# A change to a kernel

A Trainium2 kernel in raw Bass. Each change is traced through the code before it is run; then its result is given, and at the end why.

## The inputs

From the reference program:

~~~python
D_MODEL = 1024
BATCH = 1
SEQ = 256
DEPTH = 1
DEC_BATCH = 8
DEC_SEQ = 1
PAST_LEN = 2048
PAGE_SIZE = 128
N_META = 16
D_RNN = D_MODEL
N_GATE_BLOCKS = 16
GATE_BW = D_RNN // N_GATE_BLOCKS
CONV_W = 4
LRU_C = 8.0
N_HEADS = 16
HEAD_DIM = 64
N_KV = 2
GROUP = N_HEADS // N_KV
D_ATTN = N_HEADS * HEAD_DIM
D_KV = N_KV * HEAD_DIM
WINDOW = 128
BLOCK = 128
OFF_Q = D_RNN
OFF_K = OFF_Q + D_ATTN
OFF_V = OFF_K + D_KV
OFF_GR = OFF_V + D_KV
OFF_GA = OFF_GR + D_RNN
D_IN = OFF_GA + D_ATTN
D_MIX = D_RNN + D_ATTN
N_EXPERTS = 32
TOP_K = 4
D_FF = D_MODEL
SWIGLU_LIMIT = 7.0
SWIGLU_ALPHA = 1.702
MOE_BLOCK = 128
EPS = 1e-6
kernel_name = "hawk_swa_sink_moe_step"
_drawn_inputs = setup_inputs
def setup_inputs(seed: int = 0) -> dict:
    key = jax.random.key(seed)
    ks = jax.random.split(key, 28)
    f32 = jnp.float32
    def nrm(k, shape, scale):
        return jax.random.normal(k, shape, f32) * scale
    w_buf = min(WINDOW, PAST_LEN)
    a0 = jax.random.uniform(ks[15], (DEPTH, D_RNN), f32, 0.9, 0.999)
    return {
        "x_prompt": nrm(ks[0], (BATCH, SEQ, D_MODEL), 1.0),
        "x_sample": nrm(ks[1], (DEC_BATCH, DEC_SEQ, D_MODEL), 1.0),
        "cache_k": nrm(ks[2], (DEPTH, DEC_BATCH, w_buf, N_KV, HEAD_DIM), 1.0),
        "cache_v": nrm(ks[3], (DEPTH, DEC_BATCH, w_buf, N_KV, HEAD_DIM), 1.0),
        "state_conv": nrm(ks[4], (DEPTH, DEC_BATCH, CONV_W - 1, D_RNN), 1.0),
        "state_h": nrm(ks[5], (DEPTH, DEC_BATCH, D_RNN), 0.5),
        "meta_tokens": nrm(ks[6], (N_META, D_MODEL), 1.0),
        "norm_mix": 1.0 + nrm(ks[7], (DEPTH, D_MODEL), 0.02),
        "w_in": nrm(ks[8], (DEPTH, D_MODEL, D_IN), D_MODEL ** -0.5),
        "conv_w": nrm(ks[9], (DEPTH, CONV_W, D_RNN), CONV_W ** -0.5),
        "conv_b": nrm(ks[10], (DEPTH, D_RNN), 0.01),
        "w_rg": nrm(ks[11], (DEPTH, N_GATE_BLOCKS, GATE_BW, GATE_BW), GATE_BW ** -0.5),
        "b_rg": nrm(ks[12], (DEPTH, D_RNN), 0.01),
        "w_ig": nrm(ks[13], (DEPTH, N_GATE_BLOCKS, GATE_BW, GATE_BW), GATE_BW ** -0.5),
        "b_ig": nrm(ks[14], (DEPTH, D_RNN), 0.01),
        "lru_lambda": jnp.log(a0) - jnp.log1p(-a0),
        "attn_sinks": nrm(ks[16], (DEPTH, N_HEADS), 0.5),
        "w_out": nrm(ks[17], (DEPTH, D_MIX, D_MODEL), D_MIX ** -0.5),
        "norm_ffn": 1.0 + nrm(ks[18], (DEPTH, D_MODEL), 0.02),
        "w_router": nrm(ks[19], (DEPTH, D_MODEL, N_EXPERTS), D_MODEL ** -0.5),
        "b_router": nrm(ks[20], (DEPTH, N_EXPERTS), 0.01),
        "w_up": nrm(ks[21], (DEPTH, N_EXPERTS, D_MODEL, 2 * D_FF), D_MODEL ** -0.5),
        "b_up": nrm(ks[22], (DEPTH, N_EXPERTS, 2 * D_FF), 0.01),
        "w_down": nrm(ks[23], (DEPTH, N_EXPERTS, D_FF, D_MODEL), D_FF ** -0.5),
        "b_down": nrm(ks[24], (DEPTH, N_EXPERTS, D_MODEL), 0.01),
        "norm_final": 1.0 + nrm(ks[25], (D_MODEL,), 0.02),
    }
def setup_inputs(seed=0):
    import zlib
    import numpy as np
    out = dict(_drawn_inputs(seed))
    spreads = {}
    factors = {'b_rg': 25.01, 'b_ig': 12.166, 'b_up': 8.0, 'b_down': 8.0, 'norm_final': 7.877}
    for name, (base, spread) in spreads.items():
        noise = np.random.default_rng([zlib.crc32(name.encode()), seed]).standard_normal(out[name].shape)
        drawn = base * np.exp(spread * noise) if base else spread * noise
        out[name] = __import__('jax').numpy.asarray(drawn.astype(out[name].dtype))
    for name, factor in factors.items():
        out[name] = (out[name] * factor).astype(out[name].dtype)
    return out
~~~

## The kernel

This version passes the check below. Parts that the changes do not touch are left out, as marked.

~~~python
from collections import namedtuple
from contextlib import ExitStack
import numpy as np
import concourse.bass as bass
from concourse import mybir
F32 = mybir.dt.float32
BF16 = mybir.dt.bfloat16
I32 = mybir.dt.int32
U32 = mybir.dt.uint32
ALU = mybir.AluOpType
ACT = mybir.ActivationFunctionType
AX = mybir.AxisListType
P = 128
D = 1024
KB = D // P
SEQ, N_META, B_S = 256, 16, 8
L = SEQ + N_META
T = L + B_S
TAIL = T - 2 * P
TAIL_P = L - 2 * P
TILES = ((0, P), (P, P), (2 * P, TAIL))
CONV_W = 4
PAD = CONV_W - 1
N_HEADS, HEAD, N_KV = 16, 64, 2
GROUP = N_HEADS // N_KV
WINDOW = 128
OFF_Q, OFF_K = D, 2 * D
OFF_GR = OFF_K + 2 * N_KV * HEAD
OFF_GA = OFF_GR + D
E_N, TOP_K = 32, 4
LIMIT, ALPHA = 7.0, 1.702
EPS = 1e-6
LRU_C = 8.0
SLOPES = [2.0 ** (-8.0 * (h + 1) / N_HEADS) for h in range(N_HEADS)]
CAP = 64
PAIRS = E_N // 2
ROUNDS = -(-T // CAP)
NB = 512
RING = 16
EXTRA = 2
SLOT = 2048
UP_SLOTS = 2 * KB
PAIR_SLOTS = UP_SLOTS + KB
HALF = RING // 2
COLS = 256
W_IN_ORDER = ([OFF_K] + [COLS * i for i in range(4)] + [OFF_GR + COLS * i for i in range(4)]
              + [OFF_Q + COLS * i for i in range(4)] + [OFF_GA + COLS * i for i in range(4)])
N_WIN, N_WOUT = len(W_IN_ORDER), D * 2 // P // 2
TRUNK = N_WIN + N_WOUT
BLK_XR, BLK_GR, BLK_Q, BLK_GA = 2, 2 + KB, 2 + 2 * KB, 2 + 3 * KB
C_ID, C_IOTA = 0, P
C_KEEP = P + CAP * ROUNDS
C_DQ = C_KEEP
C_D2 = C_DQ + 3 * P
KEYS2 = L - P
C_DD = C_D2 + KEYS2
C_TRI = C_DD + P
C_SEL = C_TRI + P
C_SL2 = C_SEL + E_N
C_SLD = C_SL2 + N_KV
C_OH2 = C_SLD + 1
C_OHD = C_OH2 + N_KV * N_HEADS
C_END = C_OHD + N_HEADS
MASKED = -1e30
# ... lines 65 to 69 left out
    def distances(dist):
        return np.where((dist >= 0) & (dist < WINDOW), -dist, MASKED)
# ... lines 72 to 85 left out
def expert_load(i):
    return (i % 2, i // 2) if i < UP_SLOTS else ((i - UP_SLOTS) % 2, (i - UP_SLOTS) // 2)
def ring_place(n, start=False):
    m = n if start and n < RING else n - EXTRA
    slot = m % RING + HALF if m % RING < HALF else (m % RING + N_WIN) % HALF
    before = 0 if slot >= HALF else len(range(slot, TRUNK, HALF))
    return slot, m // RING, before
SEMS = """
x_loaded0 x_loaded1 x_loaded2 consts_loaded tables_loaded rows_loaded state_loaded wgate_loaded keys_loaded bias_loaded
extra_full0 extra_full1 fnorm_loaded router_loaded cache_loaded newkv_loaded zeroed consts_set squares tile_out
wr_scaled first_gather first_ready root rstd_ready xhat_ready h_tr h_evac_a h_evac_v proj_done
proj_evac xr_ready kv_tr kvtok_ready kd_tr kd_ready conv_step conv_ready sp_in sp_exp
sp_step gate_done gate_evac conv_staged kc_ready decay_ready tanh_ready ix_ready var_ready
mult_ready drive_ready rnn_gated bias_step score_done biased rowmax negmax sink_exp exp_done denom rden p_scaled
pt_done pt_evac_a pt_evac_v pv_done pv_evac qd_ready dsc_done dsc_ready dst_done
q2_ready q2_done d_p_tr d_p_ready q2_p_tr q2_p_ready d_pv_done d_pv_ready q2_pv_done q2_pv_ready sinkcol_step
x_biased x_negmax x_sink_exp x_exp x_scaled ga_sig attn_gated wout_used h_staged tail_moved x2_ready
h2_ready h2_tr h2_evac logits_done negtop top_exp selb_ready rank_done flag_ready cast_ready gather_oh weight_oh
gather_done xt_ready up_done glu_ready lin_ready sig_ready gated_ready y_ready ytr_done yt_ready gwt_tr
gwt_ready down_done yd_ready combine_done added tail_copied tail_added ring_used window_stored convout_stored
hout_stored y_final stored router_step lru_step x_step
""".split()
def program(nc, c_in, vec_cols, state_cols, key_cols, x_prompt, x_sample, cache_k, cache_v, state_conv, meta_tokens, w_in,
            w_rg, w_ig, attn_sinks, w_out, norm_ffn, w_router, b_router, w_up, b_up,
            w_down, b_down, norm_final,
            y_prompt, y_sample, new_k_p, new_v_p, new_k_s, new_v_s, new_conv_s, conv_cols, h_cols):
    ctx = ExitStack()
    with ctx:
        def sb(name, shape, dt=F32):
            return ctx.enter_context(nc.sbuf_tensor(name, shape, dt))
        s = namedtuple("Semaphores", SEMS)(*[ctx.enter_context(nc.semaphore(n)) for n in SEMS])
        ring_full = [ctx.enter_context(nc.semaphore(f"ring_full{i}")) for i in range(RING)]
        bank = [ctx.enter_context(nc.psum_tensor(f"bank{i}", [P, NB], F32)) for i in range(8)]
        ring = sb("ring", [P, RING, SLOT])
        x_tok = sb("x_tok", [P, 3, D])
        h_tok = sb("h_tok", [P, 3, D])
# ... lines 122 to 130 left out
        vec = sb("vec", [P, 80])
        NRM, CW, CB, BR, BI, LAM, NFF = 0, 8, 40, 48, 56, 64, 72
        decay = sb("decay", [P, 2 * KB])
        h0 = sb("h0", [P, KB, B_S])
        sinks = sb("sinks", [P, N_HEADS])
        stat = sb("stat", [P, 16])
        eps = sb("eps", [P, 1])
        rank_m = sb("rank_m", [P, 3, E_N])
        wts = sb("wts", [P, 3, E_N])
        flag = sb("flag", [1, 1], I32)
        snk = sb("snk", [P, 4])
        conv_out = sb("conv_out", [P, KB, PAD + B_S])
        h_out = sb("h_out", [P, KB, 1 + B_S])
        area = sb("area", [P, (nc.sbuf_usable_end - nc.sbuf_base) // 4 // 8 * 8 - 8])
        used = [0]
        def at(base, shape, dt=F32, parts=P):
            size = int(np.prod(shape)) * (2 if dt == BF16 else 4) // 4
            v = area[0:parts, base:base + size]
            used[0] = max(used[0], base + size)
            if dt != F32:
                v = v.bitcast(dt)
            if len(shape) == 2:
                v = v.rearrange("p (a b) -> p a b", a=shape[0])
            elif len(shape) == 3:
                v = v.rearrange("p (a b c) -> p a b c", a=shape[0], b=shape[1])
            return v, base + size
# ... lines 157 to 174 left out
        bias_in, _ = at(0, [1, 3 * D])
# ... lines 176 to 185 left out
        eq, o = at(o, [3 * TOP_K, E_N])
        eqw, o = at(o, [3 * TOP_K, E_N])
        sel, o = at(o, [3, E_N])
        selb, o = at(o, [3, E_N], BF16)
        cnt, o = at(o, [1, 4])
        tail3, o = at(o, [3, D // 4])
        assert o <= 2 * KB * T + 2048
        ntop, tsum = ntop[:, 0, :], tsum[:, 0, :]
        o = 2 * KB * T + 2048
        g_oh, o = at(o, [3, P])
        gw0, o = at(o, [3, P])
        gw1, o = at(o, [3, P])
        xe, o = at(o, [KB, P])
        gw_t, o = at(o, [1, T])
        glu, o = at(o, [2, COLS])
        lin, o = at(o, [2, COLS])
        sig, o = at(o, [2, COLS])
        extra0, o = at(o, [1, SLOT])
        extra1, _ = at(2 * KB * T, [1, SLOT])
        extra = (extra0[:, 0, :], extra1[:, 0, :])
        o = 0
        y_e, o = at(o, [1, D])
        y_t, o = at(o, [KB, P])
        yd, o = at(o, [1, D])
        y_e, yd, gw_t = y_e[:, 0, :], yd[:, 0, :], gw_t[:, 0, :]
        tail_sb, o = at(o, [1, NB])
        tail_sb = tail_sb[:, 0, :]
        gw = (gw0, gw1)
        upper = ring[:, HALF:RING, :].rearrange("p a b -> p (a b)")
        o = 0
        def up(n, words=T):
            nonlocal o
            v = upper[:, o:o + n * words].rearrange("p (a b) -> p a b", a=n)
            o += n * words
            return v
# ... lines 221 to 232 left out
        def rows(t):
            return TILES[t][1]
        def msk(lo, n):
            return masks[:, lo - C_KEEP:lo - C_KEEP + n]
        def h2_bank(t, half):
            return bank[((5, 6), (0, 1), (7, 4))[t][half]][:, 0:4 * rows(t)]
        lg_bank = (bank[5], bank[6], bank[7])
        BY_END = (2, 0, 1)
        QUART = D // 4
        LAST_ORDER = (0, 2, 4, 1, 3)
        def combined_bank(unit, last):
            return bank[(0, 1, 2, 3, 6)[unit] if last else 6 + unit % 2]
        block = ctx.enter_context(nc.Block())
        @block.sync
        def _(eng):
            eng.dma_start(vec[:, :], vec_cols).then_inc(s.rows_loaded, 16)
            eng.dma_start(x_tok[0:N_META, 0, :], meta_tokens).then_inc(s.x_loaded0, 16)
            eng.dma_start(x_tok[N_META:P, 0, :], x_prompt[0, 0:P - N_META, :]).then_inc(s.x_loaded0, 16)
            eng.dma_start(x_tok[:, 1, :], x_prompt[0, P - N_META:2 * P - N_META, :]).then_inc(s.x_loaded1, 16)
            eng.dma_start(x_tok[0:TAIL_P, 2, :], x_prompt[0, 2 * P - N_META:SEQ, :]).then_inc(s.x_loaded2, 16)
            eng.dma_start(x_tok[TAIL_P:TAIL, 2, :], x_sample.rearrange("b o d -> (b o) d")).then_inc(s.x_loaded2, 16)
            for n in range(TRUNK):
                if n == HALF:
# ... lines 256 to 293 left out
            def expert_dma(expert, i, dst, full):
                part = expert_load(i)[1]
                if i < UP_SLOTS:
                    eng.dma_start(dst, wup_v[expert, part]).then_inc(full, 16)
                else:
                    eng.dma_start(dst.rearrange("p (j c) -> p j c", j=2), wdn_v[expert, part]).then_inc(full, 16)
# ... lines 300 to 336 left out
            for step, t in enumerate(BY_END):
                eng.wait_ge(s.y_final, step + 1)
                if t == 0:
                    eng.dma_start(y_prompt[0, 0:P - N_META, :], h_tok[N_META:P, 0, :]).then_inc(s.stored, 16)
                elif t == 1:
                    for half, cols in enumerate((slice(0, NB), slice(NB, D))):
                        eng.wait_ge(s.y_final, step + half + 1)
                        eng.dma_start(y_prompt[0, P - N_META:2 * P - N_META, cols], h_tok[:, 1, cols]).then_inc(s.stored, 16)
                else:
                    eng.dma_start(y_prompt[0, 2 * P - N_META:SEQ, :], h_tok[0:TAIL_P, 2, :]).then_inc(s.stored, 16)
                    eng.dma_start(y_sample.rearrange("b o d -> (b o) d"), h_tok[TAIL_P:TAIL, 2, :]).then_inc(s.stored, 16)
            eng.wait_ge(s.stored, 16 * (8 + 3 + 5))
            eng.wait_ge(s.window_stored, 32)
# ... lines 350 to 352 left out
        def _(eng):
            eng.memset(ones[:, :], 1.0).then_inc(s.zeroed, 1)
            eng.memset(xr[:, :, 0:PAD], 0.0).then_inc(s.zeroed, 1)
            eng.memset(q2z[:, :, :], 0.0).then_inc(s.zeroed, 1)
            eng.memset(qdz[:, :, :], 0.0).then_inc(s.zeroed, 1)
            eng.wait_ge(s.h_tr, KB)
            eng.memset(h_tok[:, 0:2, :], 0.0).then_inc(s.zeroed, 1)
            eng.wait_ge(s.bias_loaded, 16 * 6)
            eng.tensor_copy(bias_parts[:, :], bias_in[:, :]).then_inc(s.bias_step, 1)
            for part in range(1, 3):
                r = slice(0, E_N * (3 - part))
                eng.wait_ge(s.bias_step, 2 * part - 1)
                eng.tensor_tensor(bias_in[r, :], bias_in[r, :], bias_parts[r, :], ALU.subtract).then_inc(s.bias_step, 1)
                eng.wait_ge(s.bias_step, 2 * part)
                eng.tensor_copy(bias_parts[r, :], bias_in[r, :]).then_inc(s.bias_step, 1)
            eng.wait_ge(s.bias_step, 5)
            for j in range(KB):
                eng.wait_ge(s.gate_evac, 2 * j + 2)
                eng.wait_ge(s.ix_ready, j)
                eng.tensor_tensor(b_t[:, j, :], b_t[:, j, :], xc[:, j, :], ALU.mult).then_inc(s.ix_ready, 1)
            eng.wait_ge(s.xr_ready, KB)
            eng.tensor_copy(conv_out[:, :, :], xr[:, :, L:PAD + T]).then_inc(s.conv_staged, 1)
            eng.wait_ge(s.ix_ready, KB)
            eng.wait_ge(s.lru_step, 2 * KB + 3)
            eng.tensor_copy(h_out[:, :, :], xc[:, :, L - 1:T]).then_inc(s.h_staged, 1)
            eng.tensor_tensor(m_t[:, 0:KB, :], g_r[:, :, :], xc[:, :, :], ALU.mult).then_inc(s.rnn_gated, 1)
        @block.scalar
        def _(eng):
            act = eng.activation
            eng.wait_ge(s.consts_set, 2)
            act(stat[:, 12:13], eps[:, :], ACT.Sqrt)
            eng.dma_start(keep[:, :], c_in[:, 0:C_KEEP]).then_inc(s.consts_loaded, 16)
            for t in range(3):
                eng.wait_ge((s.x_loaded0, s.x_loaded1, s.x_loaded2)[t], 32 if t != 1 else 16)
                act(h_tok[0:rows(t), t, :], x_tok[0:rows(t), t, :], ACT.Square, accum_out=stat[0:rows(t), t:t + 1])\
                    .then_inc(s.squares, 1)
                eng.wait_ge(s.squares, t + 1)
                act(stat[0:rows(t), 6 + t:7 + t], stat[0:rows(t), t:t + 1], ACT.Sqrt, bias=eps[0:rows(t), :],
                    scale=1.0 / D).then_inc(s.root, 1)
            eng.wait_ge(s.rows_loaded, 16)
            for j in range(0, KB, 2):
                eng.wait_ge(s.h_tr, j + 1)
                act(h_t[:, j, :], bank[j][:, 0:T], ACT.Copy, scale=vec[:, NRM + j:NRM + j + 1]).then_inc(s.h_evac_a, 1)
            eng.wait_ge(s.sp_in, 1)
            act(sm[:, 8:16], sm[:, 0:8], ACT.Exp).then_inc(s.sp_exp, 1)
            def evac(n, dst, **kw):
                eng.wait_ge(s.proj_done, n + 1)
                return act(dst, bank[n % 2][:, 0:T], kw.pop("func", ACT.Copy), **kw)
# ... lines 401 to 403 left out
            for j in range(KB):
# ... lines 405 to 407 left out
                if j == 2:
                    for kv in range(N_KV):
                        eng.wait_ge(s.kd_tr, kv + 1)
                        act(kd[:, kv, :], bank[6 + kv][:, 0:T], ACT.Copy).then_inc(s.kd_ready, 1)
            for j in range(KB):
                evac(BLK_GR + j, g_r[:, j, :], func=ACT.Sigmoid).then_inc(s.proj_evac, 1)
# ... lines 414 to 423 left out
            def attention_exp(j):
                for p in range(2):
                    col = 16 * (j % 2) + 8 * p
                    h = 2 * j + p
                    eng.wait_ge(s.negmax, h + 1)
                    act(sm[:, col + 4:col + 6], sm[:, col + 2:col + 4], ACT.Exp, bias=sinks[:, h:h + 1])\
                        .then_inc(s.sink_exp, 1)
                    buf = probs[:, 2 * (j % 2) + p, :]
                    for i, (lo, hi) in enumerate(((0, P), (P, 3 * P))):
                        act(buf[:, lo:hi], buf[:, lo:hi], ACT.Exp, bias=sm[:, col + 2 + i:col + 3 + i],
                            accum_out=sm[:, col + i:col + i + 1]).then_inc(s.exp_done, 1)
            def extra_exp(n, buf, width):
                col = 32 + 6 * n
                eng.wait_ge(s.x_negmax, n + 1)
                act(sm[:, col + 2:col + 3], sm[:, col + 1:col + 2], ACT.Exp, bias=snk[:, n:n + 1])\
                    .then_inc(s.x_sink_exp, 1)
                act(buf[:, 0:width], buf[:, 0:width], ACT.Exp, bias=sm[:, col + 1:col + 2],
                    accum_out=sm[:, col:col + 1]).then_inc(s.x_exp, 1)
            for st in range(2 * KB):
# ... lines 443 to 462 left out
                if st % 2 == 1:
                    if st >= 3:
                        eng.wait_ge(s.pt_done, 2 * (st // 2 - 1) + 1)
                        if st >= 5:
                            eng.wait_ge(s.pv_done, st // 2 - 1)
                        act(pt[:, 0, :], bank[6][:, 0:3 * P], ACT.Copy).then_inc(s.pt_evac_a, 1)
                    attention_exp(st // 2)
                if st >= 4 and st % 2 == 0:
                    jj = (st - 4) // 2
                    eng.wait_ge(s.pv_done, jj + 1)
                    act(m_t[:, KB + jj, 0:2 * P], bank[5][:, 0:2 * P], ACT.Copy).then_inc(s.pv_evac, 1)
                if st == 9:
                    extra_exp(0, p_2[:, 0, :], KEYS2)
# ... lines 476 to 478 left out
                if st == 13:
# ... lines 480 to 484 left out
                    eng.wait_ge(s.d_p_tr, 1)
                    act(pt_d[:, :], bank[4][:, 0:P], ACT.Copy).then_inc(s.d_p_ready, 1)
                if st == 14:
                    eng.wait_ge(s.d_pv_done, 1)
# ... lines 489 to 494 left out
            eng.wait_ge(s.pv_done, KB - 1)
            act(m_t[:, 2 * KB - 2, 0:2 * P], bank[5][:, 0:2 * P], ACT.Copy).then_inc(s.pv_evac, 1)
            eng.wait_ge(s.pt_done, 2 * (KB - 1) + 1)
            act(pt[:, 0, :], bank[6][:, 0:3 * P], ACT.Copy).then_inc(s.pt_evac_a, 1)
            eng.wait_ge(s.pv_done, KB)
            act(m_t[:, 2 * KB - 1, 0:2 * P], bank[5][:, 0:2 * P], ACT.Copy).then_inc(s.pv_evac, 1)
            eng.wait_ge(s.proj_evac, 2 + 4 * KB)
            for half in range(2):
                r = slice(4 * half, 4 * half + 4)
                act(g_a[:, r, :], g_a[:, r, :], ACT.Sigmoid).then_inc(s.ga_sig, 1)
            act(stat[:, 13:14], eps[:, :], ACT.Sqrt)
            eng.wait_ge(s.h_staged, 1)
            eng.dma_start(h_cols, h_out[:, :, :]).then_inc(s.hout_stored, 16)
            def h2_copies(t, step):
                n = rows(t)
                for half in range(2):
                    eng.wait_ge(s.h2_tr, 2 * step + half + 1)
                    act(h2_t[:, 4 * half:4 * half + 4, P * t:P * t + n],
                        h2_bank(t, half).rearrange("p (j c) -> p j c", j=4), ACT.Copy).then_inc(s.h2_evac, 1)
            eng.wait_ge(s.window_stored, 32)
            for step, t in enumerate(BY_END):
                n = rows(t)
                if t == 2:
                    eng.wait_ge(s.tile_out, 1)
                    for c in range(1, 4):
                        act(tail3[0:n, c - 1, :], bank[4][32 * c:32 * c + n, 0:QUART], ACT.Copy).then_inc(s.tail_moved, 1)
                elif t == 1:
                    h2_copies(2, 0)
                    h2_copies(0, 1)
                eng.wait_ge(s.x2_ready, 2 * step + 2)
                act(h_tok[0:n, t, :], x_tok[0:n, t, :], ACT.Square, accum_out=stat[0:n, t:t + 1]).then_inc(s.squares, 1)
                eng.wait_ge(s.squares, 3 + step + 1)
                act(stat[0:n, 6 + t:7 + t], stat[0:n, t:t + 1], ACT.Sqrt, bias=eps[0:n, :], scale=1.0 / D)\
                    .then_inc(s.root, 1)
            h2_copies(1, 2)
            for step, t in enumerate(BY_END):
                n = rows(t)
                eng.wait_ge(s.negtop, step + 1)
                act(tw[0:n, t, :], top[0:n, t, 0:TOP_K], ACT.Exp, bias=ntop[0:n, t:t + 1],
                    accum_out=tsum[0:n, t:t + 1]).then_inc(s.top_exp, 1)
            def yd_copy(q):
                eng.wait_ge(s.combine_done, 5 * q)
                for c in range(2):
                    if c == 0:
                        eng.wait_ge(s.down_done, q + 1)
                    else:
                        eng.wait_ge(s.ring_used, PAIR_SLOTS * q + PAIR_SLOTS)
                    act(yd[:, NB * c:NB * (c + 1)], bank[4 + c][:, :], ACT.Copy).then_inc(s.yd_ready, 1)
            def sigmoid(q, n):
                eng.wait_ge(s.glu_ready, 4 * q + (n + 1))
                if n < 2:
                    eng.wait_ge(s.y_ready, 4 * q)
                else:
                    eng.wait_ge(s.y_ready, 4 * q + (n - 1))
                act(sig[:, n % 2, :], glu[:, n % 2, :], ACT.Sigmoid, scale=ALPHA).then_inc(s.sig_ready, 1)
            def xe_copy(q, half):
                eng.wait_ge(s.gather_done, 2 * q + (half + 1))
                act(xe[:, 4 * half:4 * half + 4, :].rearrange("p a b -> p (a b)"), bank[6 + half][:, :], ACT.Copy)\
                    .then_inc(s.xt_ready, 1)
            def gwt_copy(q):
                eng.wait_ge(s.gwt_tr, q + 1)
                eng.wait_ge(s.combine_done, 5 * q)
                act(gw_t[:, :], bank[4][:, 0:T], ACT.Copy).then_inc(s.gwt_ready, 1)
            def yt_copy(q):
                for half in range(2):
                    eng.wait_ge(s.ytr_done, 2 * q + (half + 1))
                    act(y_t[:, 4 * half:4 * half + 4, :].rearrange("p a b -> p (a b)"), bank[6 + half][:, :], ACT.Copy)\
                        .then_inc(s.yt_ready, 1)
            def pair(q, gather_next):
                sigmoid(q, 0)
                sigmoid(q, 1)
                if gather_next:
                    xe_copy(q + 1, 0)
                sigmoid(q, 2)
                sigmoid(q, 3)
                if gather_next:
                    xe_copy(q + 1, 1)
                gwt_copy(q)
                yt_copy(q)
                yd_copy(q)
            eng.wait_ge(s.first_gather, 1)
            act(xe[:, 0:2, :].rearrange("p a b -> p (a b)"), bank[6][:, 0:2 * P], ACT.Copy).then_inc(s.first_ready, 1)
            eng.wait_ge(s.gather_done, 1)
            act(xe[:, 2:4, :].rearrange("p a b -> p (a b)"), bank[6][:, 2 * P:4 * P], ACT.Copy).then_inc(s.xt_ready, 1)
            xe_copy(0, 1)
            pair(0, True)
# ... lines 581 to 607 left out
        def _(eng):
            mm = eng.matmul
            def keep_warm(n, b):
                for _ in range(n):
                    mm(b[:, :], ones[:, :], ones[:, 0:1].to_broadcast([P, NB]), start=True, stop=True)
# ... lines 613 to 621 left out
            def scores(j):
                eng.wait_ge(s.proj_evac, BLK_Q + j + 1)
                eng.wait_ge(s.kd_ready, 2)
                eng.wait_ge(s.biased, 2 * j)
                kv = j // 4
                for lo, n in ((0, P), (P, 2 * P)):
                    for p in range(2):
                        h = slice(64 * p, 64 * p + 64)
                        m = mm(bank[2 + p][:, lo:lo + n], q_t[h, j, lo:lo + P], kd[h, kv, 0:n], start=True, stop=True)
                m.then_inc(s.score_done, 1)
            def p_transposes(j):
                eng.wait_ge(s.pt_evac_a, j)
                eng.wait_ge(s.pt_evac_v, j)
                for p in range(2):
                    eng.wait_ge(s.p_scaled, 2 * (2 * j + p) + 2)
                    for c in range(3):
                        tr = eng.transpose(bank[6 + p][:, P * c:P * (c + 1)], probs[:, 2 * (j % 2) + p, P * c:P * (c + 1)],
                                           ident)
                    tr.then_inc(s.pt_done, 1)
            def pv(j):
                eng.wait_ge(s.pt_evac_a, j + 1)
                eng.wait_ge(s.pt_evac_v, j + 1)
                eng.wait_ge(s.pv_evac, j)
                v = slice(64 * (j // 4), 64 * (j // 4) + 64)
                for p in range(2):
                    mm(bank[5][64 * p:64 * p + 64, 0:2 * P], vt[:, 0, v], pt[:, p, 0:2 * P], start=True, stop=False)
                for p in range(2):
                    m = mm(bank[5][64 * p:64 * p + 64, P:2 * P], vt[:, 1, v], pt[:, p, 2 * P:3 * P], start=False, stop=True)
                m.then_inc(s.pv_done, 1)
            def after_kv():
                eng.wait_ge(s.proj_evac, 2)
                for i in range(2):
                    for t, (lo, n) in enumerate(TILES):
                        tr = eng.transpose(bank[6 + i][0:n, P * t:P * (t + 1)], kv_t[:, i, lo:lo + n], ident)
                    tr.then_inc(s.kv_tr, 1)
            def keys_major():
                eng.wait_ge(s.kvtok_ready, 6)
                for kv in range(N_KV):
                    for t, (lo, n) in enumerate(TILES):
                        tr = eng.transpose(bank[6 + kv][:, lo:lo + n], kt4[0:n, t, P * kv:P * (kv + 1)], ident[0:n, 0:n])
                    tr.then_inc(s.kd_tr, 1)
            def gates(j):
                eng.wait_ge(s.conv_ready, j + 1)
                eng.wait_ge(s.wgate_loaded, 64)
                for g in range(2):
                    if j:
                        eng.wait_ge(s.gate_evac, 2 * j - 1 + g)
                    mm(bank[4 + g][:, 0:T], wblk[:, g, j, :], xc[:, j, :], start=True, stop=True).then_inc(s.gate_done, 1)
            def sample_scores():
                eng.wait_ge(s.qd_ready, 4)
                eng.wait_ge(s.kc_ready, 1)
                qd = qdz.rearrange("p k (g b) -> p k g b", g=GROUP)
                for b in range(B_S):
                    m = mm(bank[4][:, N_HEADS * b:N_HEADS * (b + 1)], kc_t[:, b, :], qd[:, :, :, b], start=True, stop=True)
                m.then_inc(s.dsc_done, 1)
            def last_scores():
                eng.wait_ge(s.q2_ready, 4)
                eng.wait_ge(s.pv_evac, 3)
                for kv in range(N_KV):
                    m = mm(bank[5][:, KEYS2 * kv:KEYS2 * (kv + 1)], q2z[:, kv, :], kd[:, kv, P:L], start=True, stop=True)
                m.then_inc(s.q2_done, 1)
            def sample_rows():
                eng.wait_ge(s.dsc_ready, 1)
                eng.transpose(bank[4][:, 0:P], s_t, ident).then_inc(s.dst_done, 1)
            def sample_p():
                eng.wait_ge(s.x_scaled, 3)
                eng.transpose(bank[4][:, 0:P], p_d, ident).then_inc(s.d_p_tr, 1)
            def last_p():
                eng.wait_ge(s.pv_evac, 5)
                for kv in range(N_KV):
                    eng.transpose(bank[5][:, P * kv:P * (kv + 1)], p_2[:, kv, 0:P], ident)
                for kv in range(N_KV):
                    tr = eng.transpose(bank[5][0:TAIL_P, P * (2 + kv):P * (3 + kv)], p_2[:, kv, P:KEYS2], ident)
                tr.then_inc(s.q2_p_tr, 1)
            def sample_pv():
                eng.wait_ge(s.d_p_ready, 1)
                eng.wait_ge(s.newkv_loaded, 16)
                out = bank[4][:, 0:KB * B_S].rearrange("p (j b) -> p j b", j=KB)
                pr = pt_d.rearrange("p (b k i r) -> p b k i r", b=B_S, k=N_KV, r=2)
                for b in range(B_S):
                    for kv in range(N_KV):
                        for p in range(2):
                            m = mm(out[64 * p:64 * p + 64, 4 * kv:4 * kv + 4, b], vc[:, b, HEAD * kv:HEAD * (kv + 1)],
                                   pr[:, b, kv, :, p], start=True, stop=True)
                m.then_inc(s.d_pv_done, 1)
            def last_pv():
                eng.wait_ge(s.q2_p_ready, 2)
                eng.wait_ge(s.d_pv_ready, 1)
                for kv in range(N_KV):
                    v = slice(HEAD * kv, HEAD * (kv + 1))
                    for p in range(2):
                        o, r = slice(64 * p, 64 * p + 64), slice(64 * p, 64 * p + 64)
                        mm(bank[4][o, 64 * kv:64 * kv + 64], vt[:, 1, v], pt_2[:, kv, r], start=True, stop=False)
                        m = mm(bank[4][o, 64 * kv:64 * kv + 64], vt[0:TAIL_P, 2, v], pt_2[0:TAIL_P, 2 + kv, r],
                               start=False, stop=True)
                m.then_inc(s.q2_pv_done, 1)
# ... lines 718 to 761 left out
            def out_product(g, t):
                lo, rn = TILES[t]
                w = ring[:, (N_WIN + g) % HALF, :].rearrange("p (j c) -> p j c", j=2)
                for j in range(2):
                    k = 2 * g + j
                    for c in range(4 if t == 2 else 2):
                        out = bank[4][32 * c:32 * c + rn, 0:QUART] if t == 2 else bank[2 * t + c][:, :]
                        n = QUART if t == 2 else NB
                        m = mm(out, m_t[:, k, lo:lo + rn], w[:, j, n * c:n * (c + 1)], start=(k == 0),
                               stop=(k == 2 * KB - 1), tile_position=(0, 32 * c) if t == 2 else None)
                return m
            def h2_transposes(t, step):
                n = rows(t)
                eng.wait_ge(s.x2_ready, 2 * step + 2)
                for half in range(2):
                    for i in range(4):
                        j = 4 * half + i
                        tr = eng.transpose(h2_bank(t, half)[:, n * i:n * (i + 1)], x_tok[0:n, t, P * j:P * (j + 1)],
                                           ident[0:n, 0:n])
                    tr.then_inc(s.h2_tr, 1)
            def logits(t, step):
                lo, n = TILES[t]
                eng.wait_ge(s.h2_evac, 2 * step + 2)
                for k in range(KB):
                    m = mm(lg_bank[t][0:n, 0:E_N], h2_t[:, k, lo:lo + n], wr[:, k, :],
                           start=(k == 0), stop=(k == KB - 1))
                m.then_inc(s.logits_done, 1)
            for g in range(N_WOUT // 2):
                n = N_WIN + g
# ... lines 791 to 803 left out
            for step, t in enumerate(BY_END):
# ... lines 805 to 817 left out
                if step < 2:
                    m.then_inc(s.tile_out, 1)
            eng.wait_ge(s.wr_scaled, 1)
            logits(2, 0)
# ... lines 822 to 824 left out
            keep_warm(7, bank[2])
            eng.wait_ge(s.selb_ready, 1)
            eng.wait_ge(s.cast_ready, 2)
            eng.wait_ge(s.zeroed, 1)
            for t in range(3):
                for t2 in range(t + 1):
                    mm(bank[3][:, E_N * t:E_N * (t + 1)], tri[:, :] if t2 == t else ones[:, :], selb[:, t2, :],
                       start=(t2 == 0), stop=(t2 == t))
            for t in range(3):
                m = mm(bank[3][0:1, 3 * E_N:4 * E_N], ones[:, 0:1], selb[:, t, :], start=(t == 0), stop=(t == 2))
            m.then_inc(s.rank_done, 1)
            keep_warm(7, bank[2])
            def gather(q, combined, blocks):
                eng.wait_ge(s.gather_oh, q + 1)
                if combined is not None:
                    eng.wait_ge(s.added, 5 * combined)
                for j in blocks:
                    for t, (lo, n) in enumerate(TILES):
                        m = mm(bank[6 + j // 4][:, P * (j % 4):P * (j % 4 + 1)], h_tok[0:n, t, P * j:P * (j + 1)],
                               g_oh[0:n, t, :], start=(t == 0), stop=(t == 2))
                return m
            def gather_all(q, combined):
                for half in range(2):
                    gather(q, combined, range(4 * half, 4 * half + 4)).then_inc(s.gather_done, 1)
            def combine(q, unit, last=False):
                if unit == 0:
                    eng.wait_ge(s.gwt_ready, q + 1)
                    eng.wait_ge(s.yd_ready, 2 * q + (1 if last else 2))
                elif unit == 4 and last:
# ... lines 854 to 865 left out
            def full(u, i, it):
                n = PAIR_SLOTS * u + i
                start = isinstance(it, int) and it == 0
                if start and RING <= n < RING + EXTRA:
                    eng.wait_ge((s.extra_full0, s.extra_full1)[n - RING], 16)
                    return extra[n - RING]
                slot, turn, before = ring_place(n, start)
                eng.wait_ge(ring_full[slot], 48 * it + 16 * (turn + before + 1))
                return ring[:, slot, :]
            def pair(q, u, it, pq, pipelined, first=False, last=False):
                chosen = pick[:, bass.ds(2 * pq, 2), :].rearrange("p e c -> p (e c)")
                if first:
                    gather(q, None, (0, 1)).then_inc(s.first_gather, 1)
                    eng.wait_ge(s.flag_ready, 1)
                else:
                    eng.wait_ge(s.y_ready, 4 * q)
# ... lines 882 to 967 left out
        def _(eng):
# ... lines 969 to 982 left out
            def stepper(sem):
                done = 0
                def step(ins):
                    nonlocal done
                    ins.then_inc(sem, 1)
                    done += 1
                    eng.wait_ge(sem, done)
                return step
# ... lines 991 to 1088 left out
            def pt_copy(j):
                eng.wait_ge(s.pt_done, 2 * j + 2)
                eng.wait_ge(s.pv_done, j)
                eng.tensor_copy(pt[:, 1, :], bank[7][:, 0:3 * P]).then_inc(s.pt_evac_v, 1)
            def extra_bias(n, buf, width, dist, slope, scores):
                col = 32 + 6 * n
                eng.scalar_tensor_tensor(out=buf, in0=dist, scalar=slope, in1=scores, op0=ALU.mult, op1=ALU.add)\
                   .then_inc(s.x_biased, 1)
                eng.wait_ge(s.x_biased, n + 1)
                eng.tensor_reduce(sm[:, col + 1:col + 2], buf, AX.X, ALU.max).then_inc(s.x_step, 1)
                eng.wait_ge(s.x_step, (1, 2, 7)[n])
                eng.tensor_scalar(sm[:, col + 1:col + 2], sm[:, col + 1:col + 2], snk[:, n:n + 1], -1.0,
                                  ALU.max, ALU.mult).then_inc(s.x_negmax, 1)
            def extra_sum(n, buf):
                col = 32 + 6 * n
                eng.wait_ge(s.x_exp, n + 1)
                eng.wait_ge(s.x_sink_exp, n + 1)
                eng.tensor_tensor(sm[:, col + 2:col + 3], sm[:, col + 2:col + 3], sm[:, col:col + 1], ALU.add)\
                   .then_inc(s.x_step, 1)
                eng.wait_ge(s.x_step, (3, 5, 8)[n])
                eng.reciprocal(sm[:, col + 3:col + 4], sm[:, col + 2:col + 3]).then_inc(s.x_step, 1)
                eng.wait_ge(s.x_step, (4, 6, 9)[n])
                eng.tensor_scalar(buf, buf, sm[:, col + 3:col + 4], None, ALU.mult).then_inc(s.x_scaled, 1)
# ... lines 1112 to 1180 left out
            def residual(t, step):
                n = rows(t)
                if step < 2:
                    eng.wait_ge(s.tile_out, step + 1)
                else:
                    eng.wait_ge(s.wout_used, N_WOUT)
# ... lines 1187 to 1193 left out
                        cols = slice(NB * c, NB * (c + 1))
                        src = bank[2 * t + c][0:n, :]
                    x = x_tok[0:n, t, cols]
                    eng.tensor_tensor(x, x, src, ALU.add).then_inc(s.x2_ready, 1)
            def normalise(t, step):
                n = rows(t)
                eng.wait_ge(s.root, 3 + step + 1)
                eng.reciprocal(stat[0:n, 9 + t:10 + t], stat[0:n, 6 + t:7 + t]).then_inc(s.rstd_ready, 1)
                eng.wait_ge(s.rstd_ready, 3 + step + 1)
                eng.scalar_tensor_tensor(out=h_tok[0:n, t, :], in0=x_tok[0:n, t, :], scalar=stat[0:n, 9 + t:10 + t],
                                         in1=norm_b[0:n, :], op0=ALU.mult, op1=ALU.mult).then_inc(s.h2_ready, 1)
            eng.wait_ge(s.router_loaded, 48)
            eng.tensor_tensor(wr[:, :, :], wr[:, :, :], vec[:, NFF:NFF + KB].unsqueeze(2).to_broadcast([P, KB, E_N]),
                              ALU.mult).then_inc(s.wr_scaled, 1)
            for step, t in enumerate(BY_END):
                residual(t, step)
                normalise(t, step)
            for step, t in enumerate(BY_END):
                n = rows(t)
                eng.wait_ge(s.logits_done, step + 1)
                router_step(eng.scalar_tensor_tensor(out=lg[0:n, t, :], in0=lg_bank[t][0:n, 0:E_N],
                                                     scalar=stat[0:n, 9 + t:10 + t], in1=br[0:n, :],
                                                     op0=ALU.mult, op1=ALU.add))
                router_step(eng.max(top[0:n, t, :], lg[0:n, t, :]))
                eng.tensor_scalar(ntop[0:n, t:t + 1], top[0:n, t, 0:1], -1.0, None, ALU.mult).then_inc(s.negtop, 1)
                router_step(eng.max_index(topi[0:n, t, :], top[0:n, t, :], lg[0:n, t, :]))
                router_step(eng.tensor_copy(topf[0:n, t, :], topi[0:n, t, 0:TOP_K]))
            flat = [P, 3 * TOP_K, E_N]
            router_step(eng.tensor_tensor(eq[:, :, :], iota[:, 0:E_N].unsqueeze(1).to_broadcast(flat),
                                          topf.rearrange("p t k -> p (t k)").unsqueeze(2).to_broadcast(flat),
                                          ALU.is_equal))
            router_step(eng.tensor_reduce(sel[:, :, :], eq.rearrange("p (t k) e -> p t e k", t=3), AX.X, ALU.add))
            eng.tensor_copy(selb[:, :, :], sel[:, :, :]).then_inc(s.selb_ready, 1)
            eng.wait_ge(s.rank_done, 1)
            router_step(eng.scalar_tensor_tensor(out=rank_m[:, :, :], in0=bank[3][:, 0:3 * E_N]
                                                 .rearrange("p (t e) -> p t e", t=3), scalar=1.0, in1=sel[:, :, :],
                                                 op0=ALU.add, op1=ALU.mult))
            router_step(eng.tensor_scalar(rank_m[:, :, :], rank_m[:, :, :], -1.0, None, ALU.add))
            shape = [P, 3, 2, CAP]
            view = "p t (e c) -> p t e c"
            def gather_hots(q, pq, slots):
                rk = rank_m[:, :, bass.ds(2 * pq, 2)].unsqueeze(3).to_broadcast(shape)
                eng.wait_ge(s.gather_done, 2 * q)
                eng.wait_ge(s.weight_oh, q)
                eng.tensor_tensor(g_oh.rearrange(view, e=2), slots.unsqueeze(1).unsqueeze(1).to_broadcast(shape), rk,
                                  ALU.is_equal).then_inc(s.gather_oh, 1)
            def weight_hots(q, u, pq, reused):
                wt = wts[:, :, bass.ds(2 * pq, 2)].unsqueeze(3).to_broadcast(shape)
                eng.wait_ge(s.gather_oh, q + 1)
                if reused:
                    eng.wait_ge(s.gwt_tr, q - 1)
                eng.tensor_tensor(gw[u].rearrange(view, e=2), g_oh.rearrange(view, e=2), wt, ALU.mult)\
                   .then_inc(s.weight_oh, 1)
            def one_hots(q, u, pq, slots, reused):
                gather_hots(q, pq, slots)
                weight_hots(q, u, pq, reused)
            def add(q, last=False):
                eng.wait_ge(s.added, 5 * q)
                eng.wait_ge(s.tail_added, q)
                for step, unit in enumerate(LAST_ORDER if last else range(5)):
# ... lines 1254 to 1258 left out
                    else:
                        eng.tensor_copy(tail_sb[0:TAIL, :], b[64:64 + TAIL, :]).then_inc(s.tail_copied, 1)
                        x = x_tok[0:TAIL, 2, 0:NB]
                        eng.tensor_tensor(x, x, b[0:TAIL, :], ALU.add).then_inc(s.added, 1)
                        eng.wait_ge(s.tail_copied, q + 1)
                        x = x_tok[0:TAIL, 2, NB:D]
                        eng.tensor_tensor(x, x, tail_sb[0:TAIL, :], ALU.add).then_inc(s.tail_added, 1)
            def gating(q):
                def clamp(n):
# ... lines 1268 to 1279 left out
                def finish(n):
                    eng.wait_ge(s.gated_ready, 4 * q + (n + 1))
                    eng.wait_ge(s.sig_ready, 4 * q + (n + 1))
                    if n == 0:
                        eng.wait_ge(s.ytr_done, 2 * q)
                    eng.tensor_tensor(y_e[:, COLS * n:COLS * (n + 1)], lin[:, n % 2, :], sig[:, n % 2, :], ALU.mult)\
                       .then_inc(s.y_ready, 1)
# ... lines 1287 to 1340 left out
INPUTS = ["x_prompt", "x_sample", "cache_k", "cache_v", "state_conv", "meta_tokens", "w_in", "w_rg", "w_ig", "attn_sinks",
          "w_out", "norm_ffn", "w_router", "b_router", "w_up", "b_up", "w_down", "b_down", "norm_final"]
OUTPUTS = [("y_prompt", (1, SEQ, D)), ("y_sample", (B_S, 1, D)),
# ... lines 1344 to 1346 left out
def columns(rows):
    return rows.reshape(rows.shape[0], KB, P).transpose(2, 1, 0)
def kernel(**inputs):
# ... lines 1350 to 1361 left out
    args = [nc.dram_tensor(n, a.shape, mybir.dt.from_np(a.dtype), kind="ExternalInput").ap() for n, a in arrays.items()]
    args += [nc.dram_tensor("out_" + n, shape, F32, kind="ExternalOutput").ap() for n, shape in OUTPUTS]
# ... lines 1364 to 1372 left out
~~~

## The check

Each version is built for the chip and then run in the instruction-level simulator with its race detector on. The run must end, and the outputs must be finite and agree with the reference within bounds. A version can fail by a data race, a semaphore race, a deadlock, NaN or inf, wrong values, a read of memory that it has not written, or a refusal by the build. The simulator fills memory that was never written with NaN and refuses most reads of bytes that still belong to an earlier tile.

## Change 1, to the kernel above

~~~diff
--- before.py
+++ after.py
@@ -100,7 +100,7 @@
 pt_done pt_evac_a pt_evac_v pv_done pv_evac qd_ready dsc_done dsc_ready dst_done
 q2_ready q2_done d_p_tr d_p_ready q2_p_tr q2_p_ready d_pv_done d_pv_ready q2_pv_done q2_pv_ready sinkcol_step
 x_biased x_negmax x_sink_exp x_exp x_scaled ga_sig attn_gated wout_used h_staged tail_moved x2_ready
-h2_ready h2_tr h2_evac logits_done negtop top_exp selb_ready rank_done flag_ready cast_ready gather_oh weight_oh
+h2_ready split_copy split_sub tail_spread tail_clear h2_tr h2_evac logits_done negtop top_exp selb_ready rank_done flag_ready cast_ready gather_oh weight_oh
 gather_done xt_ready up_done glu_ready lin_ready sig_ready gated_ready y_ready ytr_done yt_ready gwt_tr
 gwt_ready down_done yd_ready combine_done added tail_copied tail_added ring_used window_stored convout_stored
 hout_stored y_final stored router_step lru_step x_step
@@ -137,6 +137,7 @@
         eps = sb("eps", [P, 1])
         rank_m = sb("rank_m", [P, 3, E_N])
         wts = sb("wts", [P, 3, E_N])
+        h_tail = sb("h_tail", [P, D], BF16)
         flag = sb("flag", [1, 1], I32)
         snk = sb("snk", [P, 4])
         conv_out = sb("conv_out", [P, KB, PAD + B_S])
@@ -192,17 +193,22 @@
         assert o <= 2 * KB * T + 2048
         ntop, tsum = ntop[:, 0, :], tsum[:, 0, :]
         o = 2 * KB * T + 2048
-        g_oh, o = at(o, [3, P])
+        g_oh, o = at(o, [3, P], BF16)
         gw0, o = at(o, [3, P])
         gw1, o = at(o, [3, P])
+        hx_xe, _ = at(o, [1, D])
         xe, o = at(o, [KB, P])
         gw_t, o = at(o, [1, T])
+        hx_glu, _ = at(o, [1, D])
         glu, o = at(o, [2, COLS])
         lin, o = at(o, [2, COLS])
         sig, o = at(o, [2, COLS])
         extra0, o = at(o, [1, SLOT])
         extra1, _ = at(2 * KB * T, [1, SLOT])
         extra = (extra0[:, 0, :], extra1[:, 0, :])
+        hx = (hx_glu[:, 0, :], hx_xe[:, 0, :], hx_xe[:, 0, :])
+        parts = h_tok[:, :, :].rearrange("p a d -> p (a d)").bitcast(BF16).rearrange("p (t i d) -> p t i d", t=2, i=3)
+        TRIO = 64 + TAIL
         o = 0
         y_e, o = at(o, [1, D])
         y_t, o = at(o, [KB, P])
@@ -376,6 +382,23 @@
             eng.wait_ge(s.lru_step, 2 * KB + 3)
             eng.tensor_copy(h_out[:, :, :], xc[:, :, L - 1:T]).then_inc(s.h_staged, 1)
             eng.tensor_tensor(m_t[:, 0:KB, :], g_r[:, :, :], xc[:, :, :], ALU.mult).then_inc(s.rnn_gated, 1)
+            eng.wait_ge(s.tile_out, 1)
+            eng.memset(hx[2][0:TRIO, :], 0.0).then_inc(s.tail_clear, 1)
+            eng.wait_ge(s.h2_ready, 1)
+            for i in range(1, 3):
+                eng.tensor_copy(hx[2][32 * i:32 * i + TAIL, :], hx[2][0:TAIL, :]).then_inc(s.tail_spread, 1)
+            for i in range(1, 3):
+                eng.wait_ge(s.tail_spread, 2)
+                eng.wait_ge(s.split_copy, i)
+                r = slice(0, TRIO - 32 * i)
+                eng.tensor_tensor(hx[2][r, :], hx[2][r, :], h_tail[r, :], ALU.subtract).then_inc(s.split_sub, 1)
+            for t in range(2):
+                for i in range(2):
+                    for half in range(2):
+                        cols = slice(NB * half, NB * (half + 1))
+                        eng.wait_ge(s.split_copy, 3 + 6 * t + 2 * i + half + 1)
+                        eng.tensor_tensor(hx[t][:, cols], hx[t][:, cols], parts[:, t, i, cols], ALU.subtract)\
+                           .then_inc(s.split_sub, 1)
         @block.scalar
         def _(eng):
             act = eng.activation
@@ -511,6 +534,21 @@
                     eng.wait_ge(s.h2_tr, 2 * step + half + 1)
                     act(h2_t[:, 4 * half:4 * half + 4, P * t:P * t + n],
                         h2_bank(t, half).rearrange("p (j c) -> p j c", j=4), ACT.Copy).then_inc(s.h2_evac, 1)
+            def split_tail():
+                eng.wait_ge(s.tail_spread, 2)
+                for i in range(3):
+                    if i:
+                        eng.wait_ge(s.split_sub, i)
+                    r = slice(0, TRIO - 32 * i)
+                    act(h_tail[r, :], hx[2][r, :], ACT.Copy).then_inc(s.split_copy, 1)
+            def split(t):
+                eng.wait_ge(s.h2_ready, 2 + t)
+                for i in range(3):
+                    for half in range(2):
+                        cols = slice(NB * half, NB * (half + 1))
+                        if i:
+                            eng.wait_ge(s.split_sub, 2 + 4 * t + 2 * i - 2 + half + 1)
+                        act(parts[:, t, i, cols], hx[t][:, cols], ACT.Copy).then_inc(s.split_copy, 1)
             eng.wait_ge(s.window_stored, 32)
             for step, t in enumerate(BY_END):
                 n = rows(t)
@@ -522,11 +560,18 @@
                     h2_copies(2, 0)
                     h2_copies(0, 1)
                 eng.wait_ge(s.x2_ready, 2 * step + 2)
-                act(h_tok[0:n, t, :], x_tok[0:n, t, :], ACT.Square, accum_out=stat[0:n, t:t + 1]).then_inc(s.squares, 1)
+                if t == 2:
+                    eng.wait_ge(s.tail_clear, 1)
+                act(hx[t][0:n, :], x_tok[0:n, t, :], ACT.Square, accum_out=stat[0:n, t:t + 1]).then_inc(s.squares, 1)
                 eng.wait_ge(s.squares, 3 + step + 1)
                 act(stat[0:n, 6 + t:7 + t], stat[0:n, t:t + 1], ACT.Sqrt, bias=eps[0:n, :], scale=1.0 / D)\
                     .then_inc(s.root, 1)
+                if t == 2:
+                    split_tail()
+                elif t == 0:
+                    split(0)
             h2_copies(1, 2)
+            split(1)
             for step, t in enumerate(BY_END):
                 n = rows(t)
                 eng.wait_ge(s.negtop, step + 1)
@@ -836,12 +881,16 @@
             keep_warm(7, bank[2])
             def gather(q, combined, blocks):
                 eng.wait_ge(s.gather_oh, q + 1)
+                eng.wait_ge(s.split_copy, 15)
                 if combined is not None:
                     eng.wait_ge(s.added, 5 * combined)
                 for j in blocks:
-                    for t, (lo, n) in enumerate(TILES):
-                        m = mm(bank[6 + j // 4][:, P * (j % 4):P * (j % 4 + 1)], h_tok[0:n, t, P * j:P * (j + 1)],
-                               g_oh[0:n, t, :], start=(t == 0), stop=(t == 2))
+                    out = bank[6 + j // 4][:, P * (j % 4):P * (j % 4 + 1)]
+                    mm(out, h_tail[0:TRIO, P * j:P * (j + 1)], g_oh[0:TRIO, 2, :], start=True, stop=False)
+                    for t in range(2):
+                        for i in range(3):
+                            m = mm(out, parts[:, t, i, P * j:P * (j + 1)], g_oh[:, t, :], start=False,
+                                   stop=(t == 1 and i == 2))
                 return m
             def gather_all(q, combined):
                 for half in range(2):
@@ -1200,7 +1249,7 @@
                 eng.wait_ge(s.root, 3 + step + 1)
                 eng.reciprocal(stat[0:n, 9 + t:10 + t], stat[0:n, 6 + t:7 + t]).then_inc(s.rstd_ready, 1)
                 eng.wait_ge(s.rstd_ready, 3 + step + 1)
-                eng.scalar_tensor_tensor(out=h_tok[0:n, t, :], in0=x_tok[0:n, t, :], scalar=stat[0:n, 9 + t:10 + t],
+                eng.scalar_tensor_tensor(out=hx[t][0:n, :], in0=x_tok[0:n, t, :], scalar=stat[0:n, 9 + t:10 + t],
                                          in1=norm_b[0:n, :], op0=ALU.mult, op1=ALU.mult).then_inc(s.h2_ready, 1)
             eng.wait_ge(s.router_loaded, 48)
             eng.tensor_tensor(wr[:, :, :], wr[:, :, :], vec[:, NFF:NFF + KB].unsqueeze(2).to_broadcast([P, KB, E_N]),
@@ -1229,6 +1278,8 @@
                                                  .rearrange("p (t e) -> p t e", t=3), scalar=1.0, in1=sel[:, :, :],
                                                  op0=ALU.add, op1=ALU.mult))
             router_step(eng.tensor_scalar(rank_m[:, :, :], rank_m[:, :, :], -1.0, None, ALU.add))
+            for i in range(1, 3):
+                router_step(eng.tensor_copy(rank_m[32 * i:32 * i + TAIL, 2, :], rank_m[0:TAIL, 2, :]))
             shape = [P, 3, 2, CAP]
             view = "p t (e c) -> p t e c"
             def gather_hots(q, pq, slots):
~~~

### Trace

1. The hunks in order.
   - `SEMS` gains `split_copy`, `split_sub`, `tail_spread` and `tail_clear`.
   - `h_tail` [128, 1024] BF16 is a new SBUF tensor of 512 words per partition.
   - `g_oh` becomes BF16. `hx_xe` lies over `xe`, and `hx_glu` lies over `glu` and `lin`. `parts` is a BF16 view of `h_tok`, and `TRIO` is 88.
   - GpSimd gains a memset, two copies, two tail subtractions and eight half-row subtractions.
   - ScalarE gains `split_tail` and `split(t)`. Its Square scratch becomes `hx[t]`, with a wait on `tail_clear` for tile 2.
   - `gather` waits `split_copy >= 15` and issues seven matmuls per block instead of three.
   - `normalise` writes `hx[t]`.
   - `rank_m` tile 2 is copied to partitions 32 and 64.

2. Shapes. T = 280, so TAIL = 24 and TRIO = 88. `h_tok` holds 3·1024 fp32 words, which are 6144 BF16 elements, equal to 2·3·1024, so `parts` fits exactly. With base 4480 + 2048 = 6528, `g_oh` now takes 192 words and ends at 6720. `gw0` ends at 7104, `gw1` at 7488, `xe` and `hx_xe` at 8512, and `gw_t` at 8792. `hx_glu` covers 8792 to 9816, which is exactly `glu` plus `lin`. `sig` ends at 10328 and `extra0` at 12376. The two scratch buffers are disjoint from each other and from `gw_t`.

3. Space. `h_tail` takes 512 words from `area`, while this chain ends 192 words earlier. The other residents are in left-out lines, so the total cannot be formed. The new semaphores are four on top of roughly 150 plus 16.

4. Tail clear and spread. GpSimd waits `s.tile_out, 1` and clears rows 0 to 87. ScalarE waits `tail_clear` before its Square into rows 0 to 23. VectorE overwrites those rows after `root >= 4` and raises `h2_ready` to 1. GpSimd then copies rows 0:24 to 32:56 and to 64:88. Could a copy overtake the memset on another Q7 core? The `h2_ready` it waits for descends from `tail_clear`, the memset's own completion, so the pair is ordered. Rows 24:32 and 56:64 stay zero.

5. Tail split by hand. ScalarE at i=0 waits `tail_spread >= 2`, writes `h_tail[0:88]` and brings `split_copy` to 1. GpSimd at i=1 waits for 1, subtracts rows 0:56 and brings `split_sub` to 1. ScalarE at i=1 waits for that, rewrites rows 0:56 and reaches 2. GpSimd at i=2 waits for 2, subtracts rows 0:24 and reaches `split_sub` 2. ScalarE at i=2 waits for that, rewrites rows 0:24 and reaches `split_copy` 3. Rows 64:88 keep the high part, 32:56 the middle and 0:24 the low part. Each rewrite of `h_tail` follows the subtraction that read it.

6. Splits of tiles 0 and 1.
   - Tile 0: copies 4 and 5 are i=0. GpSimd waits 3+1=4 and 5, giving subs 3 and 4. ScalarE at i=1 waits `2 + 0 + 2 - 2 + half + 1`, that is 3 and 4, giving copies 6 and 7. GpSimd waits 6 and 7, giving subs 5 and 6. ScalarE at i=2 waits 5 and 6, giving copies 8 and 9.
   - Tile 1: the first GpSimd wait is 3+6+1=10 and subs run 7 to 10. ScalarE's first i=1 wait is 2+4+2-2+1=7, and its last copy is number 15.
   
   The PE wait of 15 is exactly the total. Each semaphore has one producing engine, so no wait can be met by a different source. The second subtraction of a half follows the first through ScalarE's copy.

7. Reuse of `hx_xe`. Does the Square of tile 1 overwrite tail residuals still in use? ScalarE already waited `split_sub >= 2`, so GpSimd has finished. Its own third tail copy is covered too, because sub 3, waited for in `split(0)`, required `split_copy >= 4`. VectorE writes `hx[1]` after `root >= 6`, behind that Square. The first `xe` copy follows `first_gather`, which follows `split_copy >= 15`. The `glu` writes belong to `gating`, whose source lies behind the same gather. This place closes.

8. `h_tok` as `parts`. The memset `h_tok[:, 0:2, :]` ran before `rnn_gated` on GpSimd. ScalarE's first `parts` write sits behind `tile_out >= 1` and `h2_ready >= 2`, so the normalised x read by the first transposes is long consumed. Storing `h_tok` as the final output follows all gathers in the printed order, although the final writes are left out. `normalise` now writes `hx[t]` and no longer `h_tok`, so `split(0)` writing bytes of the old slots 0 and 1 destroys nothing of tile 1.

9. Deadlock question. ScalarE now blocks in `split_tail` and `split(0)` before `h2_copies(2, 0)`. These blocks need VectorE's `normalise(2)` and `normalise(0)` and GpSimd's subtractions. VectorE's waits up to there include `tile_out` and `root`, and ScalarE feeds each `root` before the block that needs it. `tile_out` 2 comes from PE output products; the part of the PE loop that could wait on `h2_evac` is left out, but `logits(2, 0)`, which waits it, is printed after the loop. No cycle appears.

10. One-hots. `rank_m` has all 128 rows written, since `rank_m[:, :, :]` is computed over P, then rows 32:56 and 64:88 take copies of 0:24, each behind a `router_step` wait. Do gap rows give a NaN? `sel` there must already be zero, because `selb[:, t2, :]` enters rank matmuls over all 128 rows, so the rank is −1 and the one-hot is 0. It meets a zero row of `h_tail`. `gw[u]` also gets duplicate rows in tile 2, and the gate transposes that read it are in left-out lines. Their output is `bank[4][:, 0:T]`, 280 columns, consistent with 24 rows of tile 2.

11. Gather arithmetic. Both operands are BF16, with K=88 and then six times K=128, all onto the same 128×128 output. Only the first has `start=True`, and the last has t=1, i=2. The PSUM page of the Trainium skill says a first matmul clears bits over the whole bank, not data. Earlier finished column blocks are therefore safe, and blocks run one after another. Three BF16 parts carry about 24 bits, and 1.0 and 0.0 are exact, so the fp32 row is rebuilt.

12. Legality. Copies start at partitions 0, 32 and 64. GpSimd touches only SBUF, and BF16 outputs go to SBUF with no accumulator. The Trainium skill does not say that a GpSimd copy may not shift its start partition.

13. Earlier residents. `hx` is now written at the time of the output projection, whereas `xe`, `glu` and `lin` over the same words are written only after routing. Attention and gate buffers are dead by `tile_out >= 1`. A buffer such as `h2_t`, or the source of the `window_stored` DMAs (which the memset does not wait for), would collide if it lay in 7488 to 9816. Those placements are left out, so no collision can be shown.

14. Weighing. Counts, residual splitting, the reuse of scratch and the matmul flags all close on printed lines. The riskiest new access is GpSimd's early write of `hx[2]`, closed against attention data by `eng.wait_ge(s.tile_out, 1)` and against ScalarE by `eng.wait_ge(s.tail_clear, 1)`. The remaining doubt is an unseen alias or the area size. The forecast is that the version will pass.

Verdict before the run: it passes the check (chance of passing: 67 in 100).

### Result

The version passed the check. It also gave the right result on a Trainium2 chip.

## Why change 1 passed

A near version was refused by the build:

~~~text
AssertionError: TensorTensor input 0 (area) accesses 56 partitions starting at partition 32; an SBUF/PSUM operand of a non-DMA instruction must start at partition 0 (up to 128 partitions), 64 (up to 64) or 32 or 96 (up to 32)
  line 1415, in kernel: program(nc, *args)
  line 358, in program: @block.gpsimd
  line 394, in _: eng.tensor_tensor(hx[2][r, :], hx[2][r, :], h_tail[r, :], ALU.subtract).then_inc(s.split_sub, 1)
~~~

From that version to this one:

~~~diff
--- before.py
+++ after.py
@@ -391,5 +391,5 @@
                 eng.wait_ge(s.tail_spread, 2)
                 eng.wait_ge(s.split_copy, i)
-                r = slice(32 * i, TRIO)
+                r = slice(0, TRIO - 32 * i)
                 eng.tensor_tensor(hx[2][r, :], hx[2][r, :], h_tail[r, :], ALU.subtract).then_inc(s.split_sub, 1)
             for t in range(2):
@@ -540,5 +540,5 @@
                     if i:
                         eng.wait_ge(s.split_sub, i)
-                    r = slice(32 * i, TRIO)
+                    r = slice(0, TRIO - 32 * i)
                     act(h_tail[r, :], hx[2][r, :], ACT.Copy).then_inc(s.split_copy, 1)
             def split(t):
~~~

The easiest place to break is the partition range of the tail residual. Three BF16 parts of tile 2 sit at rows 0, 32 and 64, and the first subtraction (i=1) must cover two groups at once. `r = slice(0, TRIO - 32 * i)` makes the ranges 0:56 and 0:24, both starting at partition 0, where up to 128 partitions are allowed.

In the near version `r = slice(32 * i, TRIO)` gave 32:88 for i=1. The message names that operand: "accesses 56 partitions starting at partition 32", where at most 32 are allowed. ScalarE's copy had the same range in the second hunk; the build stopped at the subtraction before reaching it. The rule comes from the message.

The shortened range also leaves a correct split: row group 64:88 keeps the high part, 32:56 the middle and 0:24 the low part. All three groups begin as equal copies, so which group keeps which part does not matter to the sum. The `rank_m` copies at 32 and 64 cover 24 rows each, within the limit. On order, the handshake closes: `split_copy` reaches 3+6+6 = 15, the value `gather` waits for, and `split_sub` reaches 2+4+4 = 10.

The trace in hindsight. The forecast was right. Steps 5 and 6 decided the ordering and the split.
Step 12 checked only "Copies start at partitions 0, 32 and 64"; it left out the partition count per start and the subtraction and ScalarE ranges. Those ranges are 88, 56 and 24 partitions from 0, and the copies are 24 from 0, 32 and 64, all legal.
Step 3 is false on "roughly 150": `SEMS` lists 132 names before the change, so the total is 132 + 4 + 16 = 152.
Step 10 is unsupported where it says that `gw[u]` gets duplicate rows: the change copies only `rank_m`, while `gw[u]` is the one-hot times `wts`, whose rows 32:56 and 64:88 it does not copy.
Steps 3, 8, 9, 10 and 13 rested partly on left-out lines. The passing run settles the area size, the feared alias in 7488 to 9816, the deadlock question and the shifted GpSimd copy; the chip run also gave the right result.

To carry over. When a change packs several row groups into one tile and processes them together, check each compute operand's start partition together with its partition count: a start of 32 allows at most 32 partitions, and only a start of 0 allows more than 64.
